# Hybrid block: SSM, gated attention, block-product projections and convolutional feed-forward

A Trainium2 kernel in Tile, and a series of changes to it. Each change is traced through the code, then its result is given.

The kernel runs one hybrid layer on 512 tokens: a state-space branch, a gated attention branch, an output projection and a convolutional feed-forward part. Most products use a high and a low F32R part per operand, made by `split`: an Activation copy into `hi` and a subtraction into `lo` on VectorE or GpSimd, with three matmuls per product in `mm3`. The output projection multiplies 2×2 blocks of `m` and of `w_out` with seven products; several of their operands are block sums, formed in place in `m` and in `wq` or in `s2f`. Most large buffers are tagged tiles with one slot, so a new tile of a tag is first written only when every access of the earlier tile is done. Data waits are derived from the tiles' accesses, and `issue_after` and `later` add same-engine ordering edges.

## The inputs

The reference program's inputs, by name, type and shape:

~~~text
x: float32 [1, 512, 1024]
p: float32 [1, 1, 512, 256]
g_mix: float32 [1, 1024]
w_in: float32 [1, 1024, 3864]
ssm_a_re: float32 [1, 32, 64]
ssm_a_im: float32 [1, 32, 64]
ssm_log_dt: float32 [1, 32]
ssm_b_re: float32 [1, 32, 64, 16]
ssm_b_im: float32 [1, 32, 64, 16]
ssm_c_re: float32 [1, 32, 16, 64]
ssm_c_im: float32 [1, 32, 16, 64]
ssm_d: float32 [1, 512]
ssm_w_glu: float32 [1, 512, 512]
cmp_pe_k: float32 [1, 32, 64]
cmp_pe_v: float32 [1, 32, 64]
cmp_wk1: float32 [1, 2048, 128]
cmp_wk2: float32 [1, 128, 64]
cmp_wv1: float32 [1, 2048, 128]
cmp_wv2: float32 [1, 128, 64]
w_br_ssm: float32 [1, 512, 1024]
w_br_nsa: float32 [1, 512, 1024]
w_out: float32 [1, 1024, 1024]
g_ffn: float32 [1, 1024]
w_up: float32 [1, 1024, 5632]
conv_w: float32 [1, 3, 5632]
conv_b: float32 [1, 5632]
w_down: float32 [1, 2816, 1024]
g_ple: float32 [1, 1024]
w_ple_gate: float32 [1, 1024, 1024]
w_ple_proj: float32 [1, 256, 1024]
g_final: float32 [1024]
~~~

## The kernel

This version passes the check below. Parts that the changes do not touch are left out, as marked.

~~~python
import math
from contextlib import ExitStack
import concourse.bass as bass
import concourse.tile as tile
from concourse import mybir
from concourse._compat import with_exitstack
from concourse.masks import make_identity
F32 = mybir.dt.float32
F32R = mybir.dt.float32r
I32 = mybir.dt.int32
AF = mybir.ActivationFunctionType
ALU = mybir.AluOpType
AX = mybir.AxisListType
PSUM = bass.MemoryType.PSUM
MUL, ADD, SUB = ALU.mult, ALU.add, ALU.subtract
P = 128
T = 512
NQ = T // P
D = 1024
KD = D // P
H = 8
HD = 64
NCMP = 32
SSMW = 512
NPAIR = 16
L = 4
NCH = T // L
HC = NCH // 2
DFF = 2816
NF = DFF // P
PLE = 256
INW = 3864
OFF_Q = 512
OFF_KV = 1024
OFF_GATE = 1792
OFF_M = 1816
EPS = 1e-6
NEG = -1e30
MAGIC = 12582912.0
@with_exitstack
def hybrid_kernel(ctx: ExitStack, tc: tile.TileContext, A, out):
    nc = tc.nc
    V, G, S, PE = nc.vector, nc.gpsimd, nc.scalar, nc.tensor
    def dr(name, off, ap):
        t = A[name]
        return bass.AP(tensor=t.tensor, offset=t.offset + off, ap=ap)
    held = []
    holding = [False]
    def tt(o, a, b, op, e=V):
        if holding[0]:
            held.append(lambda: e.tensor_tensor(o, a, b, op=op))
        else:
            e.tensor_tensor(o, a, b, op=op)
    def ts(o, a, s1, s2=None, op0=MUL, op1=None, e=V):
        if holding[0]:
            held.append(lambda: ts(o, a, s1, s2, op0, op1, e))
        elif op1 is None:
            e.tensor_scalar(o, a, s1, None, op0=op0)
        else:
            e.tensor_scalar(o, a, s1, s2, op0=op0, op1=op1)
    def stt(o, a, s, b, op0, op1, e=V):
        e.scalar_tensor_tensor(o, a, s, b, op0=op0, op1=op1)
    gtmp = {}
    def stg(o, a, s, b, op0, op1):
        k = len(o.shape) > 2
        if k not in gtmp:
            gtmp[k] = pP.tile([P, 8, NPAIR] if k else [P, NPAIR], F32, name=f"gt{k}")
        ts(gtmp[k], a, s, None, op0, None, G)
        tt(o, gtmp[k], b, op1, G)
    def copy(o, a):
        S.activation(o, a, AF.Copy)
    def split(hi, lo, src, e=V):
        copy(hi, src)
        tt(lo, src, hi, SUB, e)
    def mm3(ps, lh, ll, rh, rl, start, stop):
        PE.matmul(ps, lh, rh, start=start, stop=False)
        PE.matmul(ps, lh, rl, start=False, stop=False)
        PE.matmul(ps, ll, rh, start=False, stop=stop)
    def pool(name, bufs=1, side=None, space=None):
        kw = {"name": name, "bufs": bufs, "reuse_waits": "tile"}
        if side:
            kw["side"] = side
        if space is not None:
            kw["space"] = space
        return tc.tile_pool(**kw)
# ... lines 86 to 89 left out
    BANKS = {"acc": 2, "s": 2, "t": 2, "o": 2}
    def bank(tag, name):
        return psp.tile([P, 512], F32, tag=tag, name=name, bufs=BANKS[tag])
    def slot(p, tag, shape, dt, name):
        return p.tile(shape, dt, tag=tag, name=name, bufs=1)
    pud = ctx.enter_context(pool("bounce", space=bass.MemoryType.DRAM))
    ident = cp.tile([P, P], F32, name="ident")
    make_identity(nc, ident)
    def small(tag, n=1, bufs=4):
        return cp.tile([P, n], F32, name=tag, tag=tag, bufs=bufs)
    sums = cp.tile([P, 8], F32, name="sums")
    ss4, minus = sums[:, :4], sums[:, 4:6]
    G.memset(minus, -0.5)
    def rstd_of(ss, ss2=None, n=1):
        v, y = (small(f"r{c}{n}", n) for c in "vy")
        ts(v, ss, 0.0 if ss2 is None else ss2, EPS, ADD, ADD, G)
        tt(y, v, minus[:, :n], ALU.pow, G)
        return y
    ROOT = 1 / math.sqrt(D)
    def square(junk, x, acc):
        S.activation(junk, x, AF.Square, scale=ROOT, accum_out=acc)
    def gvec(name, p):
        g = p.tile([P, D], F32, name="g_" + name)
        nc.sync.dma_start(g, dr(name, 0, [[0, P], [1, D]]))
        return g
    def halves(t):
        return [t[:, i * 512:i * 512 + 512] for i in range(2)]
    def scaled(dst, src, r):
        for i, (o, x) in enumerate(zip(halves(dst), halves(src))):
            if i:
                S.activation(o, x, AF.Copy, scale=r)
            else:
                ts(o, x, r)
    def to_t(xs, qt, gain, dst, banks=range(4), tags="tttt"):
        n, w = 4 // len(xs), len(xs) * P
        for b in banks:
# ... lines 126 to 135 left out
    def last(engine):
        return next(i for i in reversed(nc.cur_bb.bb.instructions) if i.engine == engine)
    turn = [0]
    def either():
        turn[0] ^= 1
        return ("acc", "o")[turn[0]]
    def wraw(name, ld, row0, c0, kt, c, raw=None):
        if raw is None:
            raw = pw.tile([P, kt * c], F32, name="wr", tag="wr", bufs=3)
            raw = raw.rearrange("p (k c) -> p k c", k=kt)
        nc.sync.dma_start(raw, dr(name, row0 * ld + c0, [[ld, P], [P * ld, kt], [1, c]]))
        return raw
    def wload(name, ld, row0, c0, kt, c, e=V, keep=None, raw=None):
        if raw is None:
            raw = wraw(name, ld, row0, c0, kt, c)
        if keep is None:
            hi = pw.tile([P, kt * c], F32R, name="wh", tag="wh").rearrange("p (k c) -> p k c", k=kt)
            lo = pw.tile([P, kt * c], F32R, name="wl", tag="wl").rearrange("p (k c) -> p k c", k=kt)
        else:
            hi, lo = keep
        split(hi, lo, raw, e)
        return hi, lo
    def proj(c0, e=V, w=None):
        hi, lo = w or wload("w_in", INW, 0, c0, KD, P, e)
        ps = bank("acc", "pj")
        for k in range(KD):
            mm3(ps, hi[:, k], lo[:, k], n1h[:, k], n1l[:, k], k == 0, k == KD - 1)
        return ps
# ... lines 164 to 171 left out
    Uc = pS.tile([P, NPAIR, NCH], F32, name="Uc")
    COS, SIN = (pS.tile([P, 8, NPAIR], F32, name=n) for n in ("COS", "SIN"))
    PR, PI = (pS.tile([P, NPAIR, 5], F32, name=n) for n in ("PR", "PI"))
    rho4 = pS.tile([P, NPAIR], F32, name="rho4")
    dcol = pS.tile([P, 4], F32, name="dcol")
    bb = pS.tile([P, 2, NPAIR, 16], F32, name="bb")
    CT = pS.tile([P, 2, NPAIR, 16], F32, name="CT")
    tab = [pS.tile([P, NPAIR, HC], F32, name=f"tab{i}") for i in range(2)]
    ZZ = [[pS.tile([P, 4, L, 2, 16], F32, name=f"Z{i}{b}") for i in range(2)] for b in range(2)]
    CX = [[pS.tile([P, 4, 5, 2, 16], F32, name=f"CX{i}{b}") for i in range(2)] for b in range(2)]
    sP = ExitStack()
    pP = sP.enter_context(pool("ssm_prep", 1, "right"))
    braw = pP.tile([P, 2, NPAIR, 16], F32, name="braw")
    bt = pP.tile([P, NPAIR, 16], F32, name="bt")
    kr, ki = (pP.tile([P, NPAIR], F32, name=n) for n in ("kr", "ki"))
    prow = pP.tile([NPAIR, 3, P], F32, name="prow")
    dlog = pP.tile([NPAIR, 2], F32, name="dlog")
    drow = pP.tile([4, P], F32, name="drow")
    perow = pP.tile([NPAIR, 2, P], F32, name="perow")
    craw = pP.tile([P, 2, 4, 2, HD], F32, name="craw")
# ... lines 192 to 197 left out
    ones = pP.tile([P, P], F32, name="ones")
    V.memset(ones, 1.0)
    one = pP.tile([1, P], F32R, name="one")
# ... lines 201 to 205 left out
    grow2 = pP.tile([2 * KD, P], F32, name="grow2")
    gains = cp.tile([P, 2, KD], F32, name="gains")
    def xload(qt):
        nc.sync.dma_start(xts[qt], dr("x", qt * P * D, [[D, P], [1, D]]))
    pTs = slot(pa, "v8", [P, 2, 2, T], F32R, "pTs")
    odds = pa.tile([P, 128], F32, name="odds")
    gates = odds[:, :96].rearrange("p (q c) -> p q c", q=NQ)
    rowok, blk = odds[:, 96:97], odds[:, 100:104]
    WV = slot(pa, "kv", [P, 2, KD, 280], F32R, "WV")
# ... lines 215 to 221 left out
    def wpload(h2):
        return wraw("w_ple_proj", D, 0, h2 * 512, 2, 512)
# ... lines 224 to 227 left out
    VCOLS = ((OFF_KV + 384, 0, P, wv0[:, 0]),
             (OFF_KV + 640, P, P + 24, slot(py, "t8", [P, KD, P + 24], F32, "wv1")))
    def vload(i):
        c0, w0, w, raw = VCOLS[i]
        nc.sync.dma_start(raw, dr("w_in", c0, [[INW, P], [P * INW, KD], [1, w]]))
# ... lines 233 to 241 left out
    def wv(x, i):
        _, w0, w, raw = VCOLS[i]
        return WV[:, x, :, w0:w0 + w], raw
    def wv_lo(i):
        tt(wv(1, i)[0], wv(1, i)[1], wv(0, i)[0], SUB)
    def v_passes(qt, passes):
        if qt not in vps:
            vps[qt] = bank(("acc", "o")[qt // 2], "vps")
        for n in passes:
            nn, x = ((n1h, 0), (n1l, 0), (n1h, 1))[n]
            for k in range(KD):
                PE.matmul(vps[qt][:, :280], nn[:, k, qt * P:(qt + 1) * P], WV[:, x, k], start=n + k == 0,
                          stop=n == 2 and k == KD - 1)
    def v_out(qt):
        ps = vps[qt]
        vv = VV[:, qt].rearrange("p b g x d -> p (b g) x d")
        split(vv[:, :, 0], vv[:, :, 1], ps[:, 0:256].rearrange("p (a d) -> p a d", d=HD))
        S.activation(gates[:, qt], ps[:, 256:280], AF.Tanh, scale=0.5)
        ts(gates[:, qt], gates[:, qt], 0.5, 0.5, MUL, ADD)
    def squared(qt):
        square(sq, xts[qt], ss4[:, qt:qt + 1])
    prm = pP.tile([P, 3, NPAIR], F32, name="prm")
    def st(name, shape=(P, NPAIR), dt=F32, tag=None):
        return pP.tile(list(shape), dt, name=name, tag=tag or name)
    def exp_of(dst, x, tag, e):
        mul = stg if e is G else stt
        xc, n, r, q = (st(f"{tag}{c}") for c in "xnrq")
# ... lines 269 to 280 left out
    def x_scaled(qt, r):
        for i, x in enumerate(halves(xts[qt])):
            stt(x, x, r, gbs[i], MUL, MUL)
# ... lines 284 to 294 left out
    def t_low(res):
        for o, ps in res:
            tt(n1l[o], ps, n1h[o], SUB)
    uw = []
    def u_split(ct, part):
        if not part:
            uw.append([pw.tile([P, KD * P], F32R, name=n, tag=n).rearrange("p (k c) -> p k c", k=KD)
                       for n in ("wh", "wl")])
            copy(uw[ct][0], uraw[ct])
        else:
            tt(uw[ct][1], uraw[ct], uw[ct][0], SUB)
    pjd = pud.tile([2, NQ, P, 512], F32, name="pjd")
    wp, eps = {}, {}
    def wp_tiles(h2):
        wp[h2] = [pw.tile([P, 2, 512], F32R, name=n, tag=n) for n in ("wh", "wl")]
    def p_turned(k):
        ps = bank("o", "ptr")
        for qt in range(NQ):
            PE.transpose(ps[:, qt * P:(qt + 1) * P], pin[:, qt, k * P:(k + 1) * P], ident)
        copy(pTs[:, 0, k], ps)
        return ps
    def e_passes(h2, qts, passes):
        for n in passes:
            for qt in qts:
                if n == 0:
                    eps[h2, qt] = bank(("acc", "o")[qt // 2], "eps")
                x, y = ((0, 0), (0, 1), (1, 0))[n]
                for k in range(2):
                    PE.matmul(eps[h2, qt], pTs[:, x, k, qt * P:(qt + 1) * P], wp[h2][y][:, k], start=n + k == 0,
                              stop=n == 1 and k == 1)
    def e_out(h2, qts):
        for qt in qts:
            t = stage[4 * h2 + qt]
            if t is None:
                t = pw.tile([P, 512], F32, name="pj", tag="mg")
            copy(t, eps[h2, qt])
            nc.sync.dma_start(pjd[h2, qt], t)
# ... lines 332 to 344 left out
    def step_sizes():
        ts(lre, prm[:, 0], -1e-4, None, ALU.min, e=G)
# ... lines 347 to 372 left out
    def pooled(n):
        for f in held[:n]:
            f()
        del held[:n]
# ... lines 377 to 388 left out
    def turns():
        tt(qs, qs, aq, MUL)
        ts(acs, acs, 1.0, None, ADD)
        ts(qc, qc, -1.0, 1.0, MUL, ADD)
        tt(at, asn, qs, MUL)
        tt(COS, acs, qc, MUL)
        tt(SIN, asn, qc, MUL)
        tt(COS, COS, at, SUB)
        tt(at, acs, qs, MUL)
        tt(SIN, SIN, at, ADD)
    with tc.manual_schedule(engines={mybir.EngineType.PE, mybir.EngineType.Activation, mybir.EngineType.DVE,
# ... lines 400 to 463 left out
        VV = slot(pa, "v8", [P, NQ, 2, 2, 2, HD], F32R, "VV")
# ... lines 465 to 494 left out
    ud = pud.tile([4, P, L, NCH], F32, name="ud")
    uhigh, ulow = [], []
    for ct in range(4):
# ... lines 498 to 501 left out
        un = pw.tile([P, L, NCH], F32, name="un", tag="mg")
# ... lines 503 to 548 left out
    FL = slot(pa, "ptc", [P, 2, 16, 2, NCMP], F32, "FL")
# ... lines 550 to 560 left out
    RC = [pS.tile([P, NPAIR], F32, name=f"RC{i}") for i in range(2)]
    tt(RC[0], rho4, COS[:, 7], MUL)
    tt(RC[1], rho4, SIN[:, 7], MUL)
    def rotate(dst, src, n, lv, tmp, e):
        sh = [P, NPAIR, n]
        cR = COS[:, 1 + lv, :, None].to_broadcast(sh)
# ... lines 567 to 573 left out
    MID = HC // 2
# ... lines 575 to 582 left out
    def mirrored():
        for t, c, sign in zip(tab, (COS, SIN), (1.0, -1.0)):
            S.activation(t[:, :, 0], c[:, 6], AF.Copy, scale=sign)
            x = t[:, :, HC - 1:HC]
            S.activation(t[:, :, 1:MID], bass.AP(tensor=x.tensor, offset=x.offset, ap=[*x.ap[:2], [-1, MID - 1]]),
                         AF.Copy, scale=sign)
    maskb = pa.tile([P, T], F32, name="maskb")
    maskc = pa.tile([P, NQ, NCMP], F32, name="maskc")
# ... lines 591 to 615 left out
    def mt4(tag, n=NCH, bufs=1):
        return pM.tile([P, 4, n], F32, name=tag, tag=tag, bufs=bufs)
    SR = [pM.tile([P, 4, NCH + 1], F32, name=f"sr{i}") for i in range(2)]
    def ssm_quarter(q, afters):
        pq = slice(4 * q, 4 * q + 4)
        un = pM.tile([P, T], F32, name="un", tag="un")
# ... lines 622 to 626 left out
        def powers(dsts, n, m, p0, p1, b0, b1, ops, e, after):
# ... lines 628 to 630 left out
            for dst, x, y, op in zip(dsts, (c0, c1), (c1, c0), ops):
                u, v = (pM.tile([P, 4, n, 16], F32, name=f"{m}{i}", tag=f"{m}{i}") for i in range(2))
# ... lines 633 to 635 left out
                with tc.issue_after(after):
                    for g, r in enumerate(halves):
                        copy(dst[r, :, :, g], u[r])
        powers((Zr, Zi), L, "z", PR, PI, bb[:, 0], bb[:, 1], (SUB, ADD), V, afters[0])
        powers((Xr, Xi), L + 1, "x", PR, PI, CT[:, 0], CT[:, 1], (ADD, SUB), G, afters[1])
        if q == 0:
            with tc.issue_after(last(mybir.EngineType.Pool)):
                for t in SR:
                    G.memset(t[:, :, 0:1], 0.0)
        WB = []
        for i, z in enumerate((Zr, Zi)):
            ps = bank("t", "wbps")
            with tc.issue_after(turned_at):
                for b in range(4):
                    PE.transpose(ps[:, b * P:(b + 1) * P], z[:, b].rearrange("p j g c -> p (j g c)"), ident)
            w = mt4(f"WB{i}")
            copy(w, ps.rearrange("p (a b) -> p a b", a=4))
            WB.append(w)
        wps = []
        for i in range(2):
            ps = bank(("s", "o")[q % 2], "wps").rearrange("p (h a c) -> p h a c", h=2, a=4)
            for b in range(4):
                PE.matmul(ps[:, :, b], WB[i][:, b], Uc[:, 4 * q + b].rearrange("p (h c) -> p h c", h=2),
                          start=True, stop=True)
            wps.append(ps)
        def mh(tag):
            return pM.tile([P, 2, 4, HC], F32, name=tag, tag=tag, bufs=2)
# ... lines 663 to 669 left out
        tps = bank("t", "tps")
        S.activation(tps.rearrange("p (a b) -> p a b", a=4), ident[:, None].to_broadcast([P, 4, P]), AF.Copy, scale=0.0)
        for b in range(4):
            for z, x, s0, s1 in ((Zr, Xr, True, False), (Zi, Xi, False, True)):
# ... lines 674 to 679 left out
        dec = pM.tile([P, 4, HC], F32, name="dec", tag="dec")
        with tc.issue_after(afters[1]):
            copy(dec, rho4[:, pq, None].to_broadcast([P, 4, HC]))
        G.memset(dec[:, :, 0:1], 0.0)
        dq = dec.rearrange(flat)
        for h in range(2):
            if h:
                c4 = [pM.tile([P, 4], F32, name=f"c4{i}", tag=f"c4{i}") for i in range(4)]
# ... lines 688 to 704 left out
        for j in range(L):
# ... lines 706 to 708 left out
            for x, s, fin in ((Xr, sr[0], False), (Xi, sr[1], True)):
                for b in range(4):
                    PE.matmul(o[b], x[:, b, j + 1].rearrange("p g c -> p (g c)"), s[:, b], start=False, stop=fin)
        stt(un, un, dcol[:, q:q + 1], yps, MUL, ADD)
        S.activation(yT[:, q].rearrange(flat), un, AF.Gelu_apprx_tanh)
    W2 = pa.tile([P, 2, HD], F32, name="W2")
    nc.sync.dma_start(W2[:, 0], dr("cmp_wk2", 0, [[HD, P], [1, HD]]))
    nc.sync.dma_start(W2[:, 1], dr("cmp_wv2", 0, [[HD, P], [1, HD]]))
    W2d = pa.tile([P, 2, HD], F32, name="W2d")
    def w2d():
        G.tensor_copy(W2d, W2[:, 0:1].to_broadcast([P, 2, HD]))
    KK = slot(pa, "kv", [P, 2, 2, T], F32R, "KK")
    KC = pa.tile([P, 2, 2, 64], F32R, name="KC")
    QT = slot(cp, "h16", [P, 4, 2, T], F32R, "QT")
    def kc0():
        G.memset(KC.bitcast(F32), 0.0)
    def w1load(nm, c, t):
        nc.sync.dma_start(t, dr(nm, c * 1024 * P, [[P, P], [P * P, 8], [1, P]]))
        return t
# ... lines 728 to 730 left out
    def compress_in(i):
        ps = proj(OFF_KV + i * P)
        for g in range(2):
            for j in range(2):
                x = ps[64 * g:64 * g + 64, j:j + 1]
                (V.tensor_copy if g else copy)(
                    FL[64 * j:64 * j + 64, i, :, g, 0:NCMP - 1],
                    bass.AP(tensor=x.tensor, offset=x.offset, ap=[x.ap[0], [2, 16], [16, NCMP - 1]]))
    def queries(i):
        w = wload("w_in", INW, 0, OFF_Q + i * P, KD, P)
        high_at.append(last(mybir.EngineType.Activation))
        ps = proj(OFF_Q + i * P, w=w)
        split(QT[:, i, 0], QT[:, i, 1], ps)
    def keys(br):
        ps = proj(OFF_KV + 256 + 256 * br)
        for g in range(2):
            s0, o0 = 64 * g, 64 * (1 - g)
            copy(KK[s0:s0 + 64, br, g], ps[s0:s0 + 64])
            tt(KK[o0:o0 + 64, br, g], ps[s0:s0 + 64], KK[s0:s0 + 64, br, g], SUB)
    def compress(i):
        hps = bank("acc", "hps")
        for c in range(2):
            if c == len(w1s[i]):
                w1s[i].append(w1load("cmp_wv1", 1, pw.tile([P, 8, P], F32, name="w1", tag="wr", bufs=3)))
# ... lines 755 to 758 left out
        h1 = pa.tile([P, 64], F32, name=f"hid{i}")
# ... lines 760 to 762 left out
        if i == 0:
            PE.matmul(kps[:, 0:64], W2d.rearrange("p a d -> p (a d)"), h1, start=True, stop=True)
            kv = kps[:, 0:64].rearrange("p (g n) -> p g n", g=2)
            for s in range(2):
                r = slice(64 * s, 64 * s + 64)
                split(KC[r, 0, :, 32 * s:32 * s + 32], KC[r, 1, :, 32 * s:32 * s + 32], kv[r])
            return None
        VC = slot(pa, "v4", [P, 2, 4, 2, HD], F32R, "VC")
        hid = pw.tile([P, 2, 4, NCMP], F32, name="hidv", tag="mg")
        V.tensor_copy(hid, h1.rearrange("p (g n) -> p g n", g=2)[:, :, None].to_broadcast([P, 2, 4, NCMP]))
        for g in range(2):
            PE.matmul(kps[:, 64 * g:64 * g + 64], hid[:, g].rearrange("p r n -> p (r n)"), W2[:, 1],
                      start=True, stop=True)
            vc = pw.tile([P, 4, HD], F32, name="vc", tag="mg")
            tt(vc, kps[:, None, 64 * g:64 * g + 64].to_broadcast([P, 4, HD]),
               blk[:, :, None].to_broadcast([P, 4, HD]), MUL)
            split(VC[:, g, :, 0], VC[:, g, :, 1], vc)
        return VC
    high_at = []
    queries(0)
    queries(1)
    turned_at = last(mybir.EngineType.PE)
    with tc.issue_after(high_at[1]):
        mirrored()
    for q in range(4):
# ... lines 788 to 791 left out
        elif q == 1:
            compress_in(0)
            compress_in(1)
            with tc.issue_after(last(mybir.EngineType.Pool)):
                w2d()
                kc0()
# ... lines 798 to 802 left out
    VC = compress(1)
# ... lines 804 to 807 left out
    def t1(dt_):
        return t1s[dt_ // 4][:, dt_ % 4]
    def gate(dst, w):
        ps = bank("acc", "pj")
        for k in range(KD):
            mm3(ps, w[0][:, k], w[1][:, k], n1h[:, k], n1l[:, k], k == 0, k == KD - 1)
            yield
        S.activation(dst, ps, AF.Tanh, scale=0.5)
    def gate_weights(i, e=G):
        return wload("w_in", INW, 0, OFF_M + i * P, KD, P, e)
    PTC = slot(pa, "ptc", [P, 2, 2, T], F32R, "PTC")
    def compressed(qt):
# ... lines 820 to 824 left out
        sc = pw.tile([P, H, NCMP], F32, name="cmps", tag="mg")
# ... lines 826 to 829 left out
        tt(sc, sc, mx[:, :, None].to_broadcast(shc), SUB)
        S.activation(sc, sc, AF.Exp, scale=HD ** -0.5)
        V.tensor_reduce(su, sc, AX.X, ADD)
        V.reciprocal(su, su)
# ... lines 834 to 838 left out
    def compressed_t(qt, sc):
        pc = bank("t", "pct")
        for g in range(2):
            PE.transpose(pc[:, g * P:(g + 1) * P], sc[:, 4 * g:4 * g + 4].rearrange("p h n -> p (h n)"), ident)
        qs_ = slice(qt * P, (qt + 1) * P)
        split(PTC[:, 0, :, qs_], PTC[:, 1, :, qs_], pc[:, 0:256].rearrange("p (g t) -> p g t", g=2))
    scs = {}
    for dt_ in range(4):
        for _ in gate(t1(dt_), gate_weights(dt_, V)):
            pass
        scs[dt_] = compressed(dt_)
        if dt_:
            compressed_t(dt_ - 1, scs[dt_ - 1])
    po = sY.enter_context(pool("att_out", 1, "right"))
    y2 = slot(po, "y16", [P, 2, 4, T], F32R, "y2")
    ys = slot(po, "t16", [P, 2, 4, T], F32R, "ys")
    for k in range(4):
        split(ys[:, 0, k], ys[:, 1, k], yT[:, k].rearrange("p j c -> p (j c)"))
    for hc in range(2):
        hi, lo = wload("ssm_w_glu", SSMW, 0, hc * 256, 4, 256, V)
        for cc in range(2):
            c = 2 * hc + cc
            ps = bank(either(), "glu")
            for k in range(4):
                mm3(ps, hi[:, k, cc * P:(cc + 1) * P], lo[:, k, cc * P:(cc + 1) * P], ys[:, 0, k], ys[:, 1, k],
                    k == 0, k == 3)
            sg, yg = (pw.tile([P, T], F32, name=n, tag="mg") for n in ("sg", "yg"))
            S.activation(sg, ps, AF.Tanh, scale=0.5)
            stt(yg.rearrange("p (c j) -> p j c", j=L), sg.rearrange("p (j c) -> p j c", j=L), 1.0, yT[:, c], ADD, MUL)
            S.activation(y2[:, 0, c], yg, AF.Copy, scale=0.5)
            stt(y2[:, 1, c], yg, 0.5, y2[:, 0, c], MUL, SUB)
            if c == 0:
                compressed_t(NQ - 1, scs[NQ - 1])
    oT = slot(py, "y8", [P, 4, T], F32, "oT")
    t1s.append(slot(po, "t16", [P, 4, T], F32, "t1b"))
    sB = ExitStack()
    pt = sB.enter_context(pool("att", 2, "right"))
    class Unit:
        def __init__(self, h, br):
            self.h, self.br = h, br
            self.g, self.i, self.r0 = h // 4, h // 2, 64 * (h % 2)
            self.pr, self.ph, self.pl = {}, {}, {}
        def queries(self, prev):
            if self.br:
                self.QQ = prev.QQ
            else:
                self.QQ = pt.tile([P, 2, T], F32R, name="QQ", tag="QQ")
                for half in range(2):
                    nc.sync.dma_start(self.QQ[64 * half:64 * half + 64].bitcast(F32),
                                      QT[self.r0:self.r0 + 64, self.i].bitcast(F32))
        def scores(self, qt):
# ... lines 890 to 894 left out
            pp = self.pr[qt] = pt.tile([P, w], F32, name=f"pr{qt}", tag=f"pr{qt}", bufs=3 if qt == NQ - 1 else 2)
            nb, su = small("nb", 1, 8), small("su", 1, 8)
            V.tensor_tensor_reduce(out=pp, in0=ps[:, :w], in1=maskb[:, T - w:], scale=-(HD ** -0.5), scalar=3e38,
                                   op0=ADD, op1=ALU.min, accum_out=nb)
            S.activation(pp, pp, AF.Exp, bias=nb, scale=-1.0, accum_out=su)
            V.reciprocal(su, su)
            c = 8 * (self.br + 1) + self.h
            ts(pp, pp, su, gates[:, qt, c:c + 1], MUL, MUL, G)
        def transposed(self, kt):
            w = T - kt * P
            ps = bank("t", "ptp")
            for qt in range(kt, NQ):
                PE.transpose(ps[:, (qt - kt) * P:(qt - kt + 1) * P],
                             self.pr[qt][:, kt * P:(kt + 1) * P], ident)
            self.ph[kt], self.pl[kt] = (pt.tile([P, T], F32R, name=n, tag=n, bufs=3)[:, :w] for n in ("ph", "pl"))
            split(self.ph[kt], self.pl[kt], ps[:, :w])
        def values(self, kt, prev):
            g = self.g
# ... lines 913 to 921 left out
            if self.br == 1 and kt == 0:
                tmp = pw.tile([64, T], F32, name="otmp", tag="mg")
                copy(tmp, self.ops[64:128])
                tt(oT[self.r0:self.r0 + 64, self.i], self.ops[0:64], tmp, ADD)
    def ssm_branch(dt_, w):
        ps = bank("acc", "br")
        c = (dt_ % 2) * P
        for k in range(4):
            mm3(ps, w[0][:, k, c:c + P], w[1][:, k, c:c + P], y2[:, 0, k], y2[:, 1, k], k == 0, k == 3)
            yield
        stt(t1(dt_), t1(dt_), 1.0, ps, ADD, MUL)
    def ssm_branches(half):
        for d2 in (2 * half, 2 * half + 1):
            yield (lambda w, d2=d2: (ssm_branch(2 * d2 + dd, w) for dd in range(2))), \
                lambda d2=d2: wload("w_br_ssm", D, 0, d2 * 256, 4, 256, G)
    def gates_of(dst, i0, n):
        for i in range(n):
            yield (lambda w, i=i: [gate(dst(i), w)]), lambda i=i: gate_weights(i0 + i, V if i0 + i < 6 or i0 + i > 9 else G)
    def fillers():
        jobs = [*gates_of(lambda i: t1(4 + i), 4, 4), *ssm_branches(0), *ssm_branches(1),
                *gates_of(lambda i: t2()[:, i], 8, 8)]
        w = jobs[0][1]()
        for n, (steps, _) in enumerate(jobs):
            nxt = jobs[n + 1][1]() if n + 1 < len(jobs) else None
            for st_ in steps(w):
                yield from st_
            w = nxt
    t2s = []
    def t2():
        if not t2s:
            t2s.append(slot(po, "y16", [P, KD, T], F32, "t2"))
        return t2s[0]
    def last_pe():
        return next(i for i in reversed(nc.cur_bb.bb.instructions) if i.engine == mybir.EngineType.PE)
    fill = fillers()
    def filled(n):
        with tc.issue_after(last_pe()):
            for _ in range(n):
                next(fill, None)
# ... lines 961 to 966 left out
    for n, u in enumerate(units):
# ... lines 968 to 970 left out
        for i in range(NQ):
# ... lines 972 to 978 left out
            pend = (u, kt, units[n - 1] if n else None)
            with tc.issue_after(gate_at):
                for _ in range(1 if nxt else 2):
                    next(fill, None)
    filled(2)
    pend[0].values(pend[1], pend[2])
    heads_at = [last(e) for e in (mybir.EngineType.Activation, mybir.EngineType.DVE)]
    sB.close()
    pm_ = sY.enter_context(pool("mix", 1, "right"))
    oS = slot(pa, "kv", [P, 2, 4, T], F32R, "oS")
    with tc.issue_after(heads_at[0]), tc.issue_after(heads_at[1]):
        for i in range(4):
            split(oS[:, 0, i], oS[:, 1, i], oT[:, i])
    HT = T // 2
    w0h = slot(pm_, "w0", [P, KD, 512], F32R, "w0h")
    w0l = [slot(py, "y8", [P, 4, 512], F32R, "w0l0"), slot(pa, "v8", [P, 4, 512], F32R, "w0l1")]
    td = pud.tile([3, 2, P, 4 * 512], F32, name="td")
    def kept(n, p, hi, src, lo=None):
        lo = src if lo is None else lo
        copy(hi.bitcast(F32R), src)
        tt(lo.bitcast(F32R), src, hi.bitcast(F32R), SUB)
        for x, t in enumerate((hi, lo)):
            nc.sync.dma_start(td[n, x, :, p * 1024:(p + 1) * 1024], t.rearrange("p k c -> p (k c)"))
    def weight_sums(p):
        wq = slot(*((cp, "h16"), (pm_, "as"))[p], [P, 4, 2, 512], F32, "wq")
        b11, b12, b21, b22 = bs = [wq[:, n] for n in range(4)]
        for n, b in enumerate(bs):
            wraw("w_out", D, (4 * (n // 2) + 2 * p) * P, 512 * (n % 2), 2, 512, raw=b)
        for r in range(2):
            split(w0h[:, 4 * r + 2 * p:4 * r + 2 * p + 2], w0l[r][:, 2 * p:2 * p + 2], bs[2 * r])
        his = slot(pa, "ptc", [P, 2, 2, 512], F32, "his")
        tt(b11, b12, b11, SUB)
        tt(b12, b22, b12, SUB)
        kept(0, p, his[:, 0], b22, slot(pa, "v4", [P, 2, 512], F32, "stl"))
        tt(b22, b22, b11, SUB)
        kept(1, p, his[:, 1], b12)
        tt(b21, b21, b22, SUB)
        kept(2, p, his[:, 0], b21)
        return b22, b11
    wsums = []
    for p in range(2):
        for _ in range(16 * p):
            next(fill, None)
        wsums.append(weight_sums(p))
    for _ in fill:
        pass
    def operand(n, dst):
        for x, t in enumerate(dst):
            nc.sync.dma_start(t.rearrange("p k c -> p (k c)").bitcast(F32), td[n, x])
        return dst
    def whole(p, tag, name):
        t = slot(p, tag, [P, 2, 4, 512], F32R, name)
        return t[:, 0], t[:, 1]
    def quarters(t):
        return t[:, 0], t[:, 1]
    bT2, bT1 = whole(pn, "nh", "bT2"), whole(pn, "nl", "bT1")
    def later(*more):
        after = ExitStack()
        for e in (mybir.EngineType.DVE, mybir.EngineType.Activation, *more):
            after.enter_context(tc.issue_after(last(e)))
        return after
    def summed_weights(i, dst):
        for p in range(2):
            split(*(x[:, 2 * p:2 * p + 2] for x in dst), wsums[p][i])
    s2f = slot(pa, "v4", [P, 4, HT], F32, "s2f")
    LOW, HIGH = slice(0, HT), slice(HT, T)
    for d2 in range(4):
        hi, lo = wload("w_br_nsa", D, 0, d2 * 256, 4, 256, V)
        for dd in range(2):
# ... lines 1048 to 1052 left out
            mg = t2()[:, dt_]
            stt(mg, mg, 1.0, ps, ADD, MUL)
            tt(mg, mg, t1(dt_), ADD, G if dt_ < 6 else V)
        m = t2()
        if d2 == 0:
            with later():
                summed_weights(0, bT2)
        elif d2 == 1:
            a11 = quarters(slot(py, "t8", [P, 2, 4, HT], F32R, "a11"))
            split(*a11, m[:, :4, LOW])
            tt(m[:, :4, LOW], m[:, :4, LOW], m[:, :4, HIGH], SUB)
            with later():
                summed_weights(1, bT1)
            as_ = slot(pm_, "as", [P, 2, 2, 4, HT], F32R, "as")
            a12, s2 = (quarters(as_[:, i]) for i in range(2))
        elif d2:
            k, h = slice(2 * d2 - 4, 2 * d2 - 2), slice(2 * d2, 2 * d2 + 2)
            split(a12[0][:, k], a12[1][:, k], m[:, h, LOW])
            tt(s2f[:, k], m[:, h, HIGH], m[:, k, LOW], SUB)
            split(s2[0][:, k], s2[1][:, k], s2f[:, k])
            tt(m[:, k, HIGH], m[:, k, HIGH], m[:, h, HIGH], ADD, G)
            tt(m[:, h, LOW], m[:, h, LOW], s2f[:, k], SUB, G)
    s14 = slot(pa, "kv", [P, 2, 2, 4, HT], F32R, "s14")
    s1, s4 = (quarters(s14[:, i]) for i in range(2))
    crow = pw.tile([44, 4, P], F32, name="crow", tag="mg")
    cvp = cp.tile([P, 4, 44], F32, name="cvp")
    for i in range(3):
        nc.sync.dma_start(crow[:, i], dr("conv_w", i * 2 * DFF, [[P, 44], [1, P]]))
    nc.sync.dma_start(crow[:, 3], dr("conv_b", 0, [[P, 44], [1, P]]))
    xg = slot(pa, "ptc", [P, 2, D], F32, "xg")
    hres = slot(cp, "h16", [P, NQ, D], F32, "hres")
    for qt in range(NQ):
        nc.sync.dma_start(hres[:, qt], dr("x", qt * P * D, [[D, P], [1, D]]))
    u = slot(pa, "v4", [P, 2, 512], F32, "u")
    ss2 = cp.tile([P, 32], F32, name="ss2")
    def squared2(qp, j, hf):
        n = 4 * qp + 2 * j + hf
        square(pw.tile([P, 512], F32, name="sq", tag="mg"), halves(hres[:, 2 * qp + j])[hf], ss2[:, n:n + 1])
    ups = {}
    def up_weights(f, kept=()):
        wab = []
        for ab in range(2):
            keep = kept[2 * ab:2 * ab + 2] or None
            wab.append(wload("w_up", 2 * DFF, 0, ab * DFF + f * P, KD, P, V if f < 2 else (V, G)[ab], keep=keep))
        ups[f] = wab, []
    def up(f, t0, t1_):
# ... lines 1099 to 1106 left out
    def wo(tags, a, b):
        for j in range(2):
            ps = bank(tags[j], "wo")
            for k in range(4):
                c = slice(j * P, j * P + P)
                mm3(ps, a[0][:, k, c], a[1][:, k, c], b[0][:, k], b[1][:, k], k == 0, k == 3)
            yield j, ps
    def onto(half, j, hf, x, e=None):
        y = hres[:, 2 * half + j, hf * 512:hf * 512 + 512]
        if e is None:
            stt(y, x, 0.5, y, MUL, ADD)
        else:
            tt(y, y, x, ADD, e)
    ordered = ExitStack()
    ordered.enter_context(tc.manual_schedule(engines={mybir.EngineType.PE}))
    for j, ps in wo("ss", a11, (w0h[:, :4], w0l[0])):
        S.activation(u[:, j], ps, AF.Copy, scale=0.5)
        onto(0, j, 0, ps)
    with later():
        split(*s1, m[:, :4, HIGH])
        split(*s4, m[:, 4:, LOW])
    for j, ps in wo(("acc", "o"), a12, (w0h[:, 4:], w0l[1])):
        onto(0, j, 0, ps)
        squared2(0, j, 0)
    ps = bank("t", "cvps")
    for i in range(4):
        PE.transpose(ps[:, i * 44:(i + 1) * 44], crow[:, i], ident[:44, :44])
    V.tensor_copy(cvp.rearrange("p a b -> p (a b)"), ps[:, :176])
    with later():
        b22 = operand(0, [slot(p_, t, [P, 4, 512], F32R, "b22" + x) for p_, t, x in ((py, "y8", "h"), (pa, "v8", "l"))])
    for j, ps in wo("ss", s2, bT2):
        stt(u[:, j], ps, 0.5, u[:, j], MUL, ADD)
        onto(1, j, 0, u[:, j], V)
    sa = slot(po, "t16", [P, 2, 2, 4, HT], F32R, "sa")
    s3, a22 = (quarters(sa[:, i]) for i in range(2))
    with later():
        split(*s3, m[:, :4, LOW])
        split(*a22, m[:, 4:, HIGH])
        up_weights(0)
        bT3 = operand(1, whole(pm_, "w0", "bT3"))
    for j, ps in wo(("acc", "o"), s1, bT1):
        stt(u[:, j], ps, 0.5, u[:, j], MUL, ADD)
        onto(0, j, 1, u[:, j], V)
    bT4 = operand(2, whole(po, "y16", "bT4"))
    w1 = slot(pm_, "as", [P, 4, KD, P], F32R, "w1")
    with later():
        up_weights(1, [w1[:, n] for n in range(4)])
    for j, ps in wo("ss", s4, b22):
# ... lines 1155 to 1158 left out
    def norm2(qp):
        for j in range(2):
            x = ss2[:, 4 * qp + 2 * j:4 * qp + 2 * j + 2]
            scaled(xg[:, j], hres[:, 2 * qp + j], rstd_of(x[:, 0:1], x[:, 1:2]))
    def turned2(qp, banks):
        to_t([xg[:, j] for j in range(2)], 2 * qp, 0, lambda x, k, q, w: (n2h, n2l)[x][:, k, q * P:q * P + w],
             banks, "tt??")
    norm2(0)
# ... lines 1167 to 1186 left out
    sums3 = pf.tile([P, 64], F32, name="sums3")
    free = {1: [f"S{i}" for i in range(20)], 2: [f"B{i}" for i in range(21)]}
    class Slot:
        def __init__(self, name, n, dt=F32, tag=None):
            self.n, self.tag = n, tag or free[n].pop(0)
            self.t = pf.tile([P, n * 512], dt, tag=self.tag, name=name, bufs=1)
        def parts(self, n=2):
            return self.t.rearrange("p (k c) -> p k c", k=n)
        def done(self):
            free[self.n].append(self.tag)
    NP = NF // 2
    NR = 5
    hid = []
    class Plain:
        def __init__(self):
            self.t = [Slot(f"ffp{n}", 2, F32R) for n in range(2)]
            self.A = [[t.parts()[:, x] for x in range(2)] for t in self.t]
            self.tmp = None
        def add(self, e, x, y):
            tt(x, x, y, MUL, G)
            split(*self.A[e], x)
        def done(self):
            for t in self.t:
                t.done()
    class Summed:
# ... lines 1212 to 1220 left out
        def add(self, e, x, y):
            tt(x[:, :HT], x[:, :HT], y[:, :HT], MUL, G)
            tt(self.A22 if e else self.S1, x[:, HT:], y[:, HT:], MUL, G)
            split(*self.A[e], x[:, :HT])
            if e == 0:
                tt(self.S3, x[:, :HT], self.S1, SUB)
                return
            tt(x[:, HT:], self.A22, self.S3, SUB)
            split(*self.S2, x[:, HT:])
            tt(self.S4, x[:, :HT], x[:, HT:], SUB)
            tt(self.S1, self.S1, self.A22, ADD)
        def split_sums(self):
            self.s23x = Slot("s23x", 2, F32R)
            p_ = self.s23x.parts()
            split(p_[:, 0], p_[:, 1], self.s23.t)
            self.s23.done()
            res = []
            for x in (self.S1, self.S4):
                res.append(Slot("s14x", 1, F32R))
                split(res[-1].t[:, :HT], res[-1].t[:, HT:], x)
            self.s1x, self.s4x = res
            self.s14.done()
# ... lines 1243 to 1245 left out
    def convolved(f):
        pss, p_ = ups[f][1], f // 2
        if f % 2 == 0:
            hid.append(Plain() if p_ < NR else Summed())
        cv = Slot("cv", 2, tag=cvs[f % 2]).parts()
        for ab in range(2):
            ps, c, t = pss[ab], ab * NF + f, cv[:, ab]
            S.activation(t, ps, AF.Identity, bias=cvp[:, 3, c:c + 1], scale=cvp[:, 2, c:c + 1])
            stt(t[:, 1:], ps[:, :T - 1], cvp[:, 1, c:c + 1], t[:, 1:], MUL, ADD)
            stt(t[:, 2:], ps[:, :T - 2], cvp[:, 0, c:c + 1], t[:, 2:], MUL, ADD)
        S.activation(cv[:, 0], cv[:, 0], AF.Gelu_apprx_tanh)
        hid[p_].add(f % 2, cv[:, 0], cv[:, 1])
    for f in range(1, NF):
# ... lines 1259 to 1264 left out
        if f >= NF - 2:
            free[2].append(cvs[f % 2])
    D0, D1 = slice(0, 512), slice(512, 1024)
    NSET = 4
# ... lines 1269 to 1271 left out
    with tc.manual_schedule(engines={mybir.EngineType.PE}):
        def load_b(c):
            b1[c], b2[c] = Slot("b1", 2), Slot("b2", 2)
            for i, t in enumerate((b1[c], b2[c])):
                wraw("w_down", D, 2 * c * P, i * 512, 2, 512, raw=t.parts())
        def sums_b(c):
            x, y = b1[c].parts(), b2[c].parts()
            e = pw.tile([P, 2 * 512], F32, name="ue", tag="wr", bufs=3).rearrange("p (k c) -> p k c", k=2)
            tt(e[:, 0], y[:, 0], x[:, 0], SUB)
            tt(e[:, 1], y[:, 1], e[:, 0], SUB)
            split(uh[:, c % NSET], ul[:, c % NSET], e)
            if c < NR + 2:
                u4[c] = pw.tile([P, 512], F32, name="u4", tag="mg")
# ... lines 1285 to 1312 left out
        def product(n, c, lhs, rhs, js=(0, 1)):
            for j in js:
                x = slice(j * P, (j + 1) * P)
                mm3(acc[n][j], lhs[0][:, x], lhs[1][:, x], rhs[0], rhs[1], c == NR, c == NP - 1)
        def onto(qt, cs, x, op=ADD, e=V):
            tt(hres[:, qt, cs], hres[:, qt, cs], x, op, e)
        WG, n3, pjs = [], {}, {}
        order = [(hf, qt) for qp in range(2) for hf in range(2) for qt in (2 * qp, 2 * qp + 1)]
        def n3_(x, k, q, w):
            s_ = n3[q // 2, x, k // n3w[q // 2]]
            return s_.parts(n3w[q // 2])[:, k % n3w[q // 2], (q % 2) * P:(q % 2) * P + w]
        n3w = (4, 4)
        def prepare():
            yield
            wg0 = []
            for c in range(4):
                wg0.append([Slot(f"wg0{x}", 2, F32R).parts() for x in "hl"])
                wload("w_ple_gate", D, 2 * c * P, 0, 2, 512, keep=wg0[c])
                if c == 3:
                    WG.append(lambda x, k: wg0[k // 2][x][:, k % 2])
                yield
            for hf, qt in order:
                pjs[hf, qt] = Slot("pj", 1).t
                nc.sync.dma_start(pjs[hf, qt], pjd[hf, qt])
            yield
            yield
            yield
            yield
            wg1 = [slot(pn, t, [P, KD, 512], F32R, n) for t, n in (("nh", "wg1h"), ("nl", "wg1l"))]
            for c in range(4):
                ks = slice(2 * c, 2 * c + 2)
                with tc.issue_after(norm_at[0]), tc.issue_after(norm_at[1]):
                    wload("w_ple_gate", D, 2 * c * P, 512, 2, 512, (V, G)[c % 2],
                          keep=(wg1[0][:, ks], wg1[1][:, ks]))
                if c == 3:
                    WG.append(lambda x, k: wg1[x][:, k])
                yield
        prep = prepare()
        next(prep)
# ... lines 1352 to 1389 left out
        def pair_of_weights():
            made[0] += 1
            n = (made[0] - 1) % 4
            if n < 2:
                return [Slot("wx", 2, F32R, tag=t.tag).parts() for t in wx[n]]
            return [pw.tile([P, 2, 512], F32R, name=n, tag=n) for n in ("wh", "wl")]
        def third(cs):
            w = pair_of_weights()
            for i, c in enumerate(cs):
                split(w[0][:, i], w[1][:, i], b2[c].parts()[:, 1])
                product(3, c, hid[c].S4, (w[0][:, i], w[1][:, i]))
                hid[c].s4x.done()
# ... lines 1402 to 1436 left out
        def summed(j):
            onto(2 + j, D0, acc[4][j], SUB)
            onto(2 + j, D0, acc[7][j])
            onto(2 + j, D1, acc[7][j])
# ... lines 1441 to 1464 left out
        def gated(hf, qt, amid=()):
            pj = pjs[hf, qt]
            pieces = ((0, 256), (256, 256)) if hf and qt == NQ - 1 else ((0, 512),)
            for i, (c0, w) in enumerate(pieces):
# ... lines 1469 to 1483 left out
                square(pw.tile([P, 512], F32, name="sq", tag="mg")[:, :w], hres[:, qt, hc], ss[qt][:, x:x + 1])
# ... lines 1485 to 1487 left out
            if hf == 1:
                xn = pw.tile([P, D], F32, name="xf", tag="wr", bufs=3)
# ... lines 1490 to 1501 left out
TCARGS = {"schedule_with_timeline_sim": True}
_INS = ['x', 'p', 'g_mix', 'w_in', 'ssm_a_re', 'ssm_a_im', 'ssm_log_dt', 'ssm_b_re', 'ssm_b_im', 'ssm_c_re', 'ssm_c_im',
        'ssm_d', 'ssm_w_glu', 'cmp_pe_k', 'cmp_pe_v', 'cmp_wk1', 'cmp_wk2', 'cmp_wv1', 'cmp_wv2', 'w_br_ssm', 'w_br_nsa',
        'w_out', 'g_ffn', 'w_up', 'conv_w', 'conv_b', 'w_down', 'g_ple', 'w_ple_gate', 'w_ple_proj', 'g_final']
_OUTS = [((1, 512, 1024), 'float32')]
def kernel(**inputs):
# ... lines 1508 to 1514 left out
    for name in _INS:
        a = _np.ascontiguousarray(inputs[name])
        arrays[f"in_{name}_dram"] = a
        args[name] = nc.dram_tensor(f"in_{name}_dram", a.shape, _mybir.dt.from_np(a.dtype), kind="ExternalInput").ap()
    outs = []
    for i, (shape, dtype) in enumerate(_OUTS):
        dt = _mybir.dt.from_np(_np.dtype(dtype))
        outs.append(nc.dram_tensor(f"out_{i}_dram", shape, dt, kind="ExternalOutput").ap())
# ... lines 1523 to 1528 left out
~~~

## The check

Each version is built for the chip and then run in the instruction-level simulator with its race detector on. The run must end, and the outputs must be finite and agree with the reference within bounds. A version can fail by a data race (a PSUM bank conflict among them), a semaphore race, a deadlock, NaN or inf, wrong values, a read of memory that it has not written, or a refusal by the build. The simulator fills memory that was never written with NaN and refuses most reads of bytes that still belong to an earlier tile. Tile gives a tile its slot at its first write; tiles of one tag take their slots in the order in which the code first writes them, while other ready work may be reordered; a deadlock over slots is found when the kernel is built.

## Change 1, to the kernel above

~~~diff
--- before.py
+++ after.py
@@ -1070,8 +1070,9 @@
             split(a12[0][:, k], a12[1][:, k], m[:, h, LOW])
             tt(s2f[:, k], m[:, h, HIGH], m[:, k, LOW], SUB)
             split(s2[0][:, k], s2[1][:, k], s2f[:, k])
-            tt(m[:, k, HIGH], m[:, k, HIGH], m[:, h, HIGH], ADD, G)
-            tt(m[:, h, LOW], m[:, h, LOW], s2f[:, k], SUB, G)
+    with later():
+        tt(m[:, :4, HIGH], m[:, :4, HIGH], m[:, 4:, HIGH], ADD)
+        tt(m[:, 4:, LOW], m[:, 4:, LOW], s2f, SUB)
     s14 = slot(pa, "kv", [P, 2, 2, 4, HT], F32R, "s14")
     s1, s4 = (quarters(s14[:, i]) for i in range(2))
     crow = pw.tile([44, 4, P], F32, name="crow", tag="mg")
@@ -1123,6 +1124,8 @@
         S.activation(u[:, j], ps, AF.Copy, scale=0.5)
         onto(0, j, 0, ps)
     with later():
+        tt(m[:, :4, HIGH], m[:, :4, HIGH], m[:, 4:, HIGH], ADD)
+        tt(m[:, 4:, LOW], m[:, 4:, LOW], s2f, SUB)
         split(*s1, m[:, :4, HIGH])
         split(*s4, m[:, 4:, LOW])
     for j, ps in wo(("acc", "o"), a12, (w0h[:, 4:], w0l[1])):
~~~

The change replaces the per-pair GpSimd updates of `m[:, k, HIGH]` and `m[:, h, LOW]` by two whole-block VectorE updates after the loop, and places the same two updates before the splits into `s1` and `s4`. Two things are to be checked: whether `s1` and `s4` are split from sums that include each addend exactly once, and whether `s2f` still owns its `v4` slot at each read.

The pair after the loop adds `m[:, 4:, HIGH]` into `m[:, :4, HIGH]` once and subtracts `s2f` from `m[:, 4:, LOW]` once. The same two lines stand again in front of `split(*s1, m[:, :4, HIGH])`. So `s1` would be split from a sum with its addend twice, and `s4` from a block less `s2f` twice. That is a fault in values, and it shows only in a run.

`slot` passes `bufs=1`, so `v4` holds one tile. `u` is first written by `S.activation(u[:, j], ps, AF.Copy, scale=0.5)` and waits for the last access of `s2f`, which is now the added `tt(m[:, 4:, LOW], m[:, 4:, LOW], s2f, SUB)` in front of the splits. `later()` puts that line behind the last VectorE instruction, `onto(0, j, 0, ps)` with j = 1. This reads the bank that the Activation copy into `u[:, 1]` reads first. The PSUM page of the Trainium skill counts such a pair of reads as a collision, so the two keep code order.

The circle is closed: copy, `u`, `s2f`, added line, `onto`, copy. Both `s` banks stay held, and the build stops before any value exists.

Verdict: it deadlocks.

Result: the version deadlocked.

~~~text
DeadlockException: Deadlock detected!
Tile bT4_4583 (needed by I-4584, InstDMACopy from kernel.py::1027) is waiting for a slot of tag 'y16' of pool 'att_out' (bufs=1); all of that tag's slots are held by t2_3856.
Tile wr_4591 (needed by I-4592, InstDMACopy from kernel.py::146) is waiting for a slot of tag 'wr' (without tag= or offset=, a tile's tag is its name) of pool 'weights' (bufs=3); all of that tag's slots are held by wr_4538, wr_4544, wr_4587.
Tile u_4421 (needed by I-4438, InstActivation from kernel.py::1124) is waiting for a slot of tag 'v4' of pool 'attn_in' (bufs=1); all of that tag's slots are held by s2f_4238.
Tile wo_4503 (needed by I-4504, InstMatmult from kernel.py::76) is waiting for a slot of tag 's' of pool 'psum' (bufs=2); all of that tag's slots are held by wo_4425, wo_4440.
[cut]
~~~

## Change 2, to the kernel above

~~~diff
--- before.py
+++ after.py
@@ -936,7 +936,7 @@
                 lambda d2=d2: wload("w_br_ssm", D, 0, d2 * 256, 4, 256, G)
     def gates_of(dst, i0, n):
         for i in range(n):
-            yield (lambda w, i=i: [gate(dst(i), w)]), lambda i=i: gate_weights(i0 + i, V if i0 + i < 6 or i0 + i > 9 else G)
+            yield (lambda w, i=i: [gate(dst(i), w)]), lambda i=i: gate_weights(i0 + i, V if i0 + i < 6 or i0 + i > 12 else G)
     def fillers():
         jobs = [*gates_of(lambda i: t1(4 + i), 4, 4), *ssm_branches(0), *ssm_branches(1),
                 *gates_of(lambda i: t2()[:, i], 8, 8)]
@@ -1019,7 +1019,8 @@
     for p in range(2):
         for _ in range(16 * p):
             next(fill, None)
-        wsums.append(weight_sums(p))
+        with tc.issue_after(heads_at[0]), tc.issue_after(heads_at[1]):
+            wsums.append(weight_sums(p))
     for _ in fill:
         pass
     def operand(n, dst):
@@ -1070,8 +1071,9 @@
             split(a12[0][:, k], a12[1][:, k], m[:, h, LOW])
             tt(s2f[:, k], m[:, h, HIGH], m[:, k, LOW], SUB)
             split(s2[0][:, k], s2[1][:, k], s2f[:, k])
-            tt(m[:, k, HIGH], m[:, k, HIGH], m[:, h, HIGH], ADD, G)
-            tt(m[:, h, LOW], m[:, h, LOW], s2f[:, k], SUB, G)
+    with later():
+        tt(m[:, :4, HIGH], m[:, :4, HIGH], m[:, 4:, HIGH], ADD)
+        tt(m[:, 4:, LOW], m[:, 4:, LOW], s2f, SUB)
     s14 = slot(pa, "kv", [P, 2, 2, 4, HT], F32R, "s14")
     s1, s4 = (quarters(s14[:, i]) for i in range(2))
     crow = pw.tile([44, 4, P], F32, name="crow", tag="mg")
~~~

The change gives GpSimd the low parts of gate weights 10 to 12, issues `weight_sums` after `heads_at`, and makes the two updates of `m` whole-block VectorE operations after the loop. Two things are to be checked: whether every earlier read of `m` sees its value from before the block updates, and whether the `heads_at` edges leave an order in which `weight_sums` obtains all its slots.

`m[:, :4, HIGH]` is read earlier by the subtraction into `m[:, :4, LOW]` at `d2 == 1`. `m[:, 4:, LOW]` is read by the two splits into `a12`, each an Activation copy and a VectorE subtraction. `s2f` reads `m[:, h, HIGH]` and `m[:, k, LOW]`, which neither update writes. `later()` places both updates behind the last VectorE instruction, the low part of `s2`, and the Activation reads are tracked as write-after-read waits. The earlier reads therefore see the old blocks. The read of `s2f` also stands above the first write of `u`, so `v4` passes on.

`heads_at` is taken after `pend[0].values(pend[1], pend[2])` and above both `weight_sums` calls. The edges bind only Activation and VectorE instructions; the loads of `wq` are issued from sync. Tags `w0` and `as` belong to the new pool `mix`. `h16`, `v8`, `ptc` and `v4` held attention operands, and the units end at that `values` call. `y8` held `oT`, read by the splits into `oS`, also above. The three subtractions moved to GpSimd keep their place in the code, and their waits for `raw`, `hi` and the earlier `wl` tile come from the tiles. Every wait points to earlier code, so an order exists.

Verdict: it passes the check.

Result: the version passed the check.

## Change 3, on top of change 2

~~~diff
--- before.py
+++ after.py
@@ -936,7 +936,7 @@
                 lambda d2=d2: wload("w_br_ssm", D, 0, d2 * 256, 4, 256, G)
     def gates_of(dst, i0, n):
         for i in range(n):
-            yield (lambda w, i=i: [gate(dst(i), w)]), lambda i=i: gate_weights(i0 + i, V if i0 + i < 6 or i0 + i > 12 else G)
+            yield (lambda w, i=i: [gate(dst(i), w)]), lambda i=i: gate_weights(i0 + i, V if i0 + i < 6 or i0 + i > 9 else G)
     def fillers():
         jobs = [*gates_of(lambda i: t1(4 + i), 4, 4), *ssm_branches(0), *ssm_branches(1),
                 *gates_of(lambda i: t2()[:, i], 8, 8)]
~~~

The change returns the low-part subtraction of gate weights 10 to 12 from GpSimd to VectorE. Two things are to be checked: whether VectorE's queue, with the `weight_sums` subtractions and these in code order, contains no wait that closes a cycle over the `wr`, `wh` and `wl` slots, and whether each `lo` is computed from the finished `hi` and `raw` before the gate's matmuls read it.

`weight_sums` loads with `raw=b` into `wq` and splits into `w0h`, `w0l`, `his`, `stl` and `wq` itself. It takes no slot of `wr`, `wh` or `wl`. Its VectorE subtractions wait for the `w_out` loads, Activation copies and tiles that end above it. The diff adds no tile and moves no first write; only the engine of three subtractions differs. In `fillers`, `nxt = jobs[n + 1][1]()` precedes the steps of job n, so job n-1's matmuls are traced before pair n+1 is written. A `wr` tile, one of three, ends after the copy and the subtraction of its own `wload`. Each wait in VectorE's queue is for earlier code, and no cycle can close.

`split` first traces `copy(hi, src)` on Activation, then `tt(lo, src, hi, SUB, e)`. The subtraction waits for the load of `raw` and for the copy. `mm3` reads `lo` in `PE.matmul(ps, ll, rh, start=False, stop=stop)`, which waits for it. Both inputs start at partition 0, so the Vector page's hazard of inputs in different quadrants does not arise.

Verdict: it passes the check.

Result: the version passed the check.

## Change 4, on top of change 3

~~~diff
--- before.py
+++ after.py
@@ -1019,8 +1019,7 @@
     for p in range(2):
         for _ in range(16 * p):
             next(fill, None)
-        with tc.issue_after(heads_at[0]), tc.issue_after(heads_at[1]):
-            wsums.append(weight_sums(p))
+        wsums.append(weight_sums(p))
     for _ in fill:
         pass
     def operand(n, dst):
~~~

The change removes the `heads_at` ordering edges around both calls of `weight_sums`, leaving those around the splits into `oS`. Two things are to be checked: whether the first writes of `wq`, `his` and `stl` still wait for the last readers of the earlier tiles in their slots, and whether the Activation and VectorE queues can then always advance past the `weight_sums` instructions without a cycle of waits.

`wq` is first written by the `nc.sync.dma_start` in `wraw`. `issue_after` binds only instructions on the engine of its argument, here Activation and VectorE, so these loads carried no such edge in the version it starts from either. `his` is first written by the Activation copy in `kept`, and `stl` by the VectorE subtraction there. Each tag has one slot, and a new tile waits for the release of the earlier one, which depends on all of its accesses. For `ptc` that is `PTC`, for `v4` it is `VC`, and for `h16` it is `QT`, read by the loads in `Unit.queries`. These waits come from the tiles and remain.

Without the edges, `weight_sums` instructions may move ahead of attention work on their queues. An instruction that first writes one of these tiles gets its slot only after the earlier tile's release, which needs only work traced above it. The second call's `his` and `stl` wait for the stores to `td` of the first call, traced above it. No wait points forward, so both queues advance. The kernel at the top also calls `weight_sums` without these edges, and it passes.

Verdict: it passes the check.

Result: the version passed the check.

## Change 5, on top of change 2

~~~diff
--- before.py
+++ after.py
@@ -865,8 +865,7 @@
             sg, yg = (pw.tile([P, T], F32, name=n, tag="mg") for n in ("sg", "yg"))
             S.activation(sg, ps, AF.Tanh, scale=0.5)
             stt(yg.rearrange("p (c j) -> p j c", j=L), sg.rearrange("p (j c) -> p j c", j=L), 1.0, yT[:, c], ADD, MUL)
-            S.activation(y2[:, 0, c], yg, AF.Copy, scale=0.5)
-            stt(y2[:, 1, c], yg, 0.5, y2[:, 0, c], MUL, SUB)
+            split(y2[:, 0, c], y2[:, 1, c], yg)
             if c == 0:
                 compressed_t(NQ - 1, scs[NQ - 1])
     oT = slot(py, "y8", [P, 4, T], F32, "oT")
~~~

The change fills `y2` with `split` of `yg`, replacing a copy scaled by 0.5 and a matching scaled subtraction. Two things are to be checked: whether the scale of `y2` that reaches `t1` through `ssm_branch` matches the scale of the term it is added to in `mg`, and whether the two halves of `y2` together represent the intended value before `yg` gives up its `mg` slot.

`S.activation(sg, ps, AF.Tanh, scale=0.5)` gives tanh(ps/2), and the `stt` into `yg` forms (sg + 1) · yT, which is 2 · sigmoid(ps) · yT. The replaced lines scaled this by 0.5 in both halves; `split` scales by nothing, so `y2` is now twice the gated value. `ssm_branch` multiplies `y2` by the weights and forms `stt(t1(dt_), t1(dt_), 1.0, ps, ADD, MUL)`. With `t1` a tanh of half the gate, that factor is 2 · sigmoid, so the SSM term enters `mg` with 4. The attention term enters by `stt(mg, mg, 1.0, ps, ADD, MUL)` with 2. The projection's 0.5, in `onto` and in the writes of `u`, then leaves the SSM term at 2 and the attention term at 1, where both have to be 1.

`split` copies `yg` to the high half and puts `yg` minus that copy in the low half. The `mg` slot of `yg` waits for both reads, so the halves represent `yg` faithfully, which is the doubled value. The residual, and the output after it, is wrong where the SSM term is not zero.

Verdict: it gives wrong values.

Result: the version gave wrong values.

~~~text
output 0 (1, 512, 1024): relative error 4.080e-01 (under 2e-2 is asked for); farthest at (0, 400, 370): 30.87411117553711 for -20.58539581298828
~~~

## Change 6, to the kernel above

~~~diff
--- before.py
+++ after.py
@@ -936,7 +936,7 @@
                 lambda d2=d2: wload("w_br_ssm", D, 0, d2 * 256, 4, 256, G)
     def gates_of(dst, i0, n):
         for i in range(n):
-            yield (lambda w, i=i: [gate(dst(i), w)]), lambda i=i: gate_weights(i0 + i, V if i0 + i < 6 or i0 + i > 9 else G)
+            yield (lambda w, i=i: [gate(dst(i), w)]), lambda i=i: gate_weights(i0 + i, V if i0 + i < 6 else G)
     def fillers():
         jobs = [*gates_of(lambda i: t1(4 + i), 4, 4), *ssm_branches(0), *ssm_branches(1),
                 *gates_of(lambda i: t2()[:, i], 8, 8)]
~~~

The change moves the low-part subtraction of gate weights 10 to 15 from VectorE to GpSimd. Two things are to be checked: whether GpSimd's longer queue still lets every `wh` and `wl` tile be written and released without a cycle of waits, and whether each GpSimd subtraction waits for the Activation copy into `hi` and finishes before the gate's matmuls read `lo`.

The condition now yields VectorE only for `i0 + i < 6`, so gates 10 to 15 join 6 to 9 on GpSimd: six more subtractions of 1024 elements per partition. Tile calls and their order are unchanged. `fillers` traces job n-1's matmuls before `jobs[n + 1][1]()` writes a new pair, so a GpSimd write of `wl` waits only for matmuls above it in the code. GpSimd's other printed work here is the low parts for gates 6 to 9 and for `ssm_branches`, and the `ts(pp, pp, su, ...)` of attention, which waits for VectorE and Activation results traced above it. The updates of `m` on GpSimd come after `for _ in fill:`, below every gate. All waits point backwards, and no cycle arises.

In `split`, the Activation copy writes `hi`, then `tt(lo, src, hi, SUB, e)` reads it on GpSimd, so a semaphore wait orders the two. `mm3` reads `lo` on TensorE, which waits for the subtraction. `raw`, `hi` and `lo` are SBUF tiles, which matters because the GPSIMD page says that this engine has no PSUM access. Gates 6 to 9 already take their low parts from GpSimd in the passing kernel.

Verdict: it passes the check.

Result: the version passed the check.

## Change 7, to the kernel above

~~~diff
--- before.py
+++ after.py
@@ -1070,8 +1070,6 @@
             split(a12[0][:, k], a12[1][:, k], m[:, h, LOW])
             tt(s2f[:, k], m[:, h, HIGH], m[:, k, LOW], SUB)
             split(s2[0][:, k], s2[1][:, k], s2f[:, k])
-            tt(m[:, k, HIGH], m[:, k, HIGH], m[:, h, HIGH], ADD, G)
-            tt(m[:, h, LOW], m[:, h, LOW], s2f[:, k], SUB, G)
     s14 = slot(pa, "kv", [P, 2, 2, 4, HT], F32R, "s14")
     s1, s4 = (quarters(s14[:, i]) for i in range(2))
     crow = pw.tile([44, 4, P], F32, name="crow", tag="mg")
~~~

The change deletes the two GpSimd updates, of `m[:, k, HIGH]` and `m[:, h, LOW]`, from the last branch of the loop. Two things are to be checked: whether `m[:, :4, HIGH]` and `m[:, 4:, LOW]` hold the operands that the products need when `s1` and `s4` are split from them, and whether `u` takes the `v4` slot only after the last remaining read of `s2f`.

Call the blocks of `m` A11 = `m[:, :4, LOW]`, A12 = `m[:, 4:, LOW]`, A21 = `m[:, :4, HIGH]` and A22 = `m[:, 4:, HIGH]`. At `d2 == 1` the first block becomes A11 - A21, so `s2f` is S2 = A22 - A11 + A21. `weight_sums` returns T1 = B12 - B11 and T2 = B22 - T1. The upper-right block has to be A11·B11 + S2·T2 + s1·T1 + s4·B22. With s1 = A21 + A22 and s4 = A12 - S2 this reduces to A11·B12 + A12·B22.

The deleted lines formed exactly those two sums. Now `split(*s1, m[:, :4, HIGH])` takes A21 alone and `split(*s4, m[:, 4:, LOW])` takes A12 alone. The block keeps S2·B22 - A22·T1 too much, and `onto(0, j, 1, u[:, j], V)` adds a `u` without A22·T1 to tokens 0 to 255, columns 512 to 1023.

The remaining reads of `s2f` are the copy and subtraction of `split(s2[0][:, k], s2[1][:, k], s2f[:, k])`, above the first write of `u`. So `v4` passes on correctly, and the values are what fails.

Verdict: it gives wrong values.

Result: the version gave wrong values.

~~~text
output 0 (1, 512, 1024): relative error 8.613e-01 (under 2e-2 is asked for); farthest at (0, 36, 687): -53.19382858276367 for 64.92733001708984
~~~
